# A change to a kernel

A Trainium2 kernel in Tile for eight cores. Each change is traced through the code before it is run; then its result is given, and at the end why.

## The inputs

From the reference program:

~~~python
D_MODEL = 1024
BATCH = 1
SEQ = 256
DEPTH = 2
N_MIXERS = 2
HEAD_DIM = 64
MIX_WIDTH = D_MODEL
MEM_HEADS = 4
MEM_WIDTH = MEM_HEADS * HEAD_DIM
TOK_WIDTH = MIX_WIDTH - MEM_WIDTH
MEM_LEN = 256
S5_GROUP_CH = 16
S5_GROUPS = TOK_WIDTH // S5_GROUP_CH
S5_STATE = 64
DT_MIN = 0.001
DT_MAX = 0.1
MOBA_HEADS = TOK_WIDTH // HEAD_DIM
MOBA_BLOCK = 256
MOBA_TOPK = 3
Q_CHUNK = 32
FFN_HIDDEN = -(-(8 * D_MODEL) // (3 * 256)) * 256
N_S5_LAYERS = (DEPTH + 1) // 2
N_MOBA_LAYERS = DEPTH // 2
RMS_EPS = 1e-6
NEG_INF = -1e30
kernel_name = "hybrid_s5_moba_memory_trunk"
~~~

The reference program's inputs, by name, type and shape, before any split over the cores:

~~~text
x: bfloat16 [1, 256, 1024]
mem: bfloat16 [1, 256, 1024]
mem_norm_g: bfloat16 [1024]
w_mem_kv: bfloat16 [1024, 512]
mix_norm_g: bfloat16 [2, 1024]
s5_w_in: bfloat16 [1, 1024, 1024]
s5_lambda_re: bfloat16 [1, 48, 64]
s5_lambda_im: bfloat16 [1, 48, 64]
s5_log_dt: bfloat16 [1, 48]
s5_b_re: bfloat16 [1, 48, 64, 16]
s5_b_im: bfloat16 [1, 48, 64, 16]
s5_c_re: bfloat16 [1, 48, 16, 64]
s5_c_im: bfloat16 [1, 48, 16, 64]
s5_d: bfloat16 [1, 768]
s5_w_glu: bfloat16 [1, 768, 768]
s5_b_glu: bfloat16 [1, 768]
moba_w_in: bfloat16 [1, 1024, 2560]
w_out: bfloat16 [2, 1024, 1024]
ffn_norm_g: bfloat16 [2, 1024]
w_gate: bfloat16 [2, 1024, 2816]
w_up: bfloat16 [2, 1024, 2816]
w_down: bfloat16 [2, 2816, 1024]
final_norm_g: bfloat16 [1024]
~~~

## The kernel

This version passes the check below. Parts that the changes do not touch are left out, as marked.

~~~python
import numpy as np
import concourse.bass as bass
import concourse.tile as tile
from concourse import mybir
from concourse.masks import make_identity
BF = mybir.dt.bfloat16
F16 = mybir.dt.float16
F32 = mybir.dt.float32
ALU = mybir.AluOpType
ACTF = mybir.ActivationFunctionType
AX = mybir.AxisListType
ET = mybir.EngineType
ALL = ("core_a", "core_b", "hbm")
GROUPS = [list(range(8))]
EPS = 1e-6
MAGIC = 12582912.0
TWO_PI = 6.283185307179586
# ... lines 18 to 23 stand in the diff
        "s5_b_re": (None, ALL, None, None),
        "s5_b_im": (None, ALL, None, None),
        "s5_c_re": (None, ALL, None, None),
        "s5_c_im": (None, ALL, None, None),
        "s5_d": (None, ALL),
        "s5_w_glu": (None, None, ALL),
# ... lines 30 to 57 left out
def kernel(tc, ins, outs):
    nc = tc.nc
    V, A, P, T, S = nc.vector, nc.scalar, nc.gpsimd, nc.tensor, nc.sync
    out = outs[0]
    core_tab = nc.inline_tensor(_core_table(), name="core_tab")
    lane_tab = nc.inline_tensor(_lane_table(), name="lane_tab")
    x = ins["x"][0]
    mem = ins["mem"][0]
    def after(dma, ins_):
        if ins_ is not None:
            tc.add_manual_dep(dma.ins, ins_.ins.name, mybir.DependencyInfo(mybir.DependencyClass.Sync, mybir.DependencyReason.DATA), reason="load pacing")
        return dma
# ... lines 70 to 74 left out
    ):
        def sb(shape, dt, name):
            return sp.tile(shape, dt, name=name)
        def rot(shape, dt, tag, bufs=2):
            return rp.tile(shape, dt, name=tag, tag=tag, bufs=bufs)
        def ps_mm(shape, name, dt=F32):
            return pp.tile(shape, dt, name=name, tag="mm", bufs=4)
        def ps_tp(shape, name, dt=BF):
            return pp.tile(shape, dt, name=name, tag="tp", bufs=3)
        def ps_sm(shape, name, dt=F32):
# ... lines 85 to 97 stand in the diff
        bglu = sb([96, 1], BF, "bglu")
        gfr = sb([4, 256], BF, "gfr")
        win = wp.tile([128, 8, 160], BF, name="win")
        wkv = wp.tile([128, 8, 96], BF, name="wkv")
        wglu = wp.tile([96, 8, 96], BF, name="wglu")
        wo = [wp.tile([128, 8, 128], BF, name=f"wo{l}") for l in range(2)]
        wgu = [wp.tile([128, 8, 2, 352], BF, name=f"wgu{l}") for l in range(2)]
        wd = [wp.tile([128, 3, 1024], BF, name=f"wd{l}") for l in range(2)]
        ctab = wp.tile([128, 202], F32, name="ctab")
# ... lines 107 to 179 stand in the diff
        P.iota(ntab[:, 0:4], [[-1, 4]], base=3, channel_multiplier=0, allow_small_or_imprecise_dtypes=True)
        P.iota(ntab[:, 4:9], [[1, 5]], base=0, channel_multiplier=0, allow_small_or_imprecise_dtypes=True)
        P.iota(ntab[:, 9:73], [[4, 64]], base=0, channel_multiplier=0, allow_small_or_imprecise_dtypes=True)
        gm = wp.tile([128, 2], F32, name="gm")
        V.memset(gm[:], 0.0)
# ... lines 185 to 188 left out
        mhalf = wp.tile([128, 2], F32, name="mhalf")
# ... lines 190 to 195 left out
        for ri in range(2):
# ... lines 197 to 199 left out
        sel4 = wp.tile([4, 128], BF, name="sel4")
        V.tensor_copy(sel4[:].rearrange("p (b q) -> p b q", b=4), ident[0:4, 0:4].unsqueeze(2).to_broadcast([4, 4, 32]))
        identh = wp.tile([128, 128], F16, name="identh")
        V.tensor_copy(identh[:], ident[:])
        nident = wp.tile([128, 128], F16, name="nident")
        V.tensor_scalar_mul(nident[:], ident[:], -1.0)
        identf = wp.tile([128, 128], F32, name="identf")
# ... lines 207 to 212 stand in the diff
        ag_s = [[sb([128, 8, 1], F32, f"ag_s{l}{h}") for h in range(2)] for l in range(3)]
# ... lines 214 to 220 stand in the diff
        ):
            sem_of = {id(t): s for t, s in zip(recvs, cc_.sems)}
            def gather(dst, src):
                s = sem_of[id(dst)]
                inc = cc_.remote_dma_broadcast_einops(dst[:], src, remote_sem=s, repeat="R p f -> S p R f")
                cc_.wait_inc(s, inc, acquire=[dst[:]])
            def alltoall(dst, src, pat, **kw):
                s = sem_of[id(dst)]
                inc = cc_.remote_dma_broadcast_einops(dst[:], src, remote_sem=s, rearrange=pat, **kw)
                cc_.wait_inc(s, inc, acquire=[dst[:]])
            def rstd_from(ss, r):
# ... lines 232 to 263 stand in the diff
            V.tensor_copy(lam[:].rearrange("p a b -> p (a b)"), rT[:])
            ld = sb([128, 2, 3], F32, "ld")
            V.tensor_tensor(ld[:], lam[:], dt[:].unsqueeze(1).to_broadcast([128, 2, 3]), op=ALU.mult)
            mag = sb([128, 3, 9], F32, "mag")
            V.tensor_tensor(mag[:], ld[:, 0, :].unsqueeze(2).to_broadcast([128, 3, 9]),
                            ntab[:, 0:9].unsqueeze(1).to_broadcast([128, 3, 9]), op=ALU.mult)
            A.activation(mag[:].rearrange("p a b -> p (a b)"), mag[:].rearrange("p a b -> p (a b)"), ACTF.Exp)
# ... lines 271 to 293 stand in the diff
            P.memset(m4[:, :, :, 0:1], 0.0)
            bd = sb([128, 2, 3, 32], BF, "bd")
            P.tensor_tensor(bd[:].rearrange("p r a (g c) -> p (r a) g c", g=2),
                            bc[:].rearrange("p r a c -> p (r a) c").unsqueeze(2).to_broadcast([128, 6, 2, 16]),
                            gm[:].unsqueeze(1).unsqueeze(3).to_broadcast([128, 6, 2, 16]), op=ALU.mult)
# ... lines 299 to 301 left out
            P.tensor_tensor(dsum[:], den[:, 0], den[:, 1], op=ALU.add)
            pw = sb([128, 2, 3, 9], F32, "pw")
            V.tensor_tensor(pw[:], tr[:], mag[:].unsqueeze(1).to_broadcast([128, 2, 3, 9]), op=ALU.mult)
            w1p = {}
            pairs = {"ir": (1, 0), "rr": (0, 0), "ii": (1, 1), "ri": (0, 1)}
# ... lines 307 to 324 stand in the diff
                wps = ps_mm([128, 3, 128], f"w1ps{ri}")
                for q in range(3):
                    T.matmul(wps[:, q], w1p[a][:, q].rearrange("p j c -> p (j c)"), identh[:], start=True, stop=False)
                    T.matmul(wps[:, q], w1p[b][:, q].rearrange("p j c -> p (j c)"), idn[:], start=False, stop=True)
                A.copy(w1[ri][:].rearrange("p a n -> p (a n)"), wps[:].rearrange("p a n -> p (a n)"))
            make_w1(0)
            make_w1(1)
            V.tensor_copy(cc[:, :, 1, :], cc[:, :, 0, :])
# ... lines 333 to 345 stand in the diff
            P.tensor_tensor(fq[:], nm[:], lp[:, 1:2].to_broadcast([128, 2, 3]), op=ALU.mult)
            ff = sb([128, 2, 3], F32, "ff")
            P.tensor_tensor(ff[:, 0], fp[:, 0], fq[:, 1], op=ALU.add)
            P.tensor_tensor(ff[:, 1], fp[:, 1], fq[:, 0], op=ALU.subtract)
            qa = sb([128, 2, 3, 5], F32, "qa")
            qb = sb([128, 2, 3, 5], F32, "qb")
            qn = sb([128, 2, 3, 5], F32, "qn")
            P.tensor_tensor(qa[:], pw[:, :, :, 4:9], ff[:, 0].unsqueeze(1).unsqueeze(3).to_broadcast([128, 2, 3, 5]), op=ALU.mult)
# ... lines 354 to 379 stand in the diff
                            gm[:].unsqueeze(1).unsqueeze(3).to_broadcast([128, 6, 2, 16]), op=ALU.mult)
            cw = {}
            def make_cw(key, eng):
                qr, cr = {"ii": (1, 1), "rr": (0, 0), "ri": (0, 1), "ir": (1, 0)}[key]
                cw[key] = sb([128, 3, 5, 32], F32, "cw_" + key)
                eng.tensor_tensor(cw[key][:], qn[:, qr].unsqueeze(3).to_broadcast([128, 3, 5, 32]),
# ... lines 386 to 417 stand in the diff
            ec = ek[:, 0].unsqueeze(1).to_broadcast([128, 2, 3, 64])
            es = ek[:, 1:3]
            f1 = lambda t: t[:].rearrange("p r a k -> p (r a k)")
            t1 = sb([128, 2, 3, 64], F32, "t1")
# ... lines 422 to 430 left out
            V.tensor_tensor(p1[:, :, :, 1:65], w[:], ec, op=ALU.mult)
            V.tensor_tensor(p2[:, :, :, 1:65], w[:], es, op=ALU.mult)
            for q in range(3):
                for ri in range(2):
                    for j in range(4):
                        T.matmul(tps[32 * j:32 * j + 32, q], bd[:, ri, q, :],
# ... lines 437 to 444 stand in the diff
                ks = slice(32 * h, 32 * h + 32)
                y = ps_mm([128, 128], f"y{h}")
                steps = [dtoe, toe, (0, p1, 0), (1, p1, 1), (1, p2, 0), (0, p2, 1)]
                for i in range(4):
                    for si, st in enumerate(steps):
                        for q in range(3):
                            o = y[32 * q:32 * q + 32, 32 * i:32 * i + 32]
                            if st is dtoe or st is toe:
                                T.matmul(o, st[:, q, 32 * i:32 * i + 32], U[:, q, h, :],
                                         start=(si == 0), stop=False, tile_position=(0, 32 * q))
                            else:
                                wi, src, part = st
                                T.matmul(o, cfa[wi][:, q, 4 + i, :], src[:, part, q, ks],
                                         start=False, stop=(si == 5), tile_position=(0, 32 * q))
                A.activation(y_own[h][:], y[0:96, :], ACTF.Gelu)
# ... lines 460 to 495 stand in the diff
                A.activation(pr[:, 0:nk], s_in, ACTF.Exp, bias=bias, scale=scale, accum_out=rs[:])
                V.reciprocal(rs[:], rs[:])
                V.tensor_scalar_mul(pr[:, 0:nk], pr[:, 0:nk], rs[:])
                return pr
            def flip(pr, nk, tag, ev):
                n = nk // 128
                tp = ps_tp([128, 2, 128], "tp_" + tag, F16)
                for k in range(n):
                    T.transpose(tp[:, k, :], pr[:, 128 * k:128 * k + 128], identh[:])
# ... lines 505 to 521 stand in the diff
                    T.matmul(z[:], wglu[:, k, :], ag_y[h][:, k, :], start=(k == 0), stop=(k == 7))
                th = rot([96, 128], F32, "th")
                A.activation(th[:], z[:], ACTF.Tanh, bias=bh[:], scale=0.5)
                pT = flip(prm0[h], 256, "m", V)
                mo = ps_mm([128, 128], f"mo{h}")
                for k in range(2):
                    T.matmul(mo[96:128, :], vm[:, k, :], pT[:, k, :], start=(k == 0), stop=(k == 1), tile_position=(0, 96))
# ... lines 529 to 535 stand in the diff
                for i, (lhs, rhs) in enumerate(terms):
                    T.matmul(acc[:], lhs, rhs, start=(i == 0), stop=False)
                for k in range(8):
                    T.matmul(acc[:], wo[l][:, k, :], ag_m[l][h][:, k, :], start=False, stop=(k == 7))
                return acc
            def share_x(acc, g, dst, l, h):
                snd = rot([128, 128], F16, "snd", 4)
                d = A.mul(snd[:], acc[:], g)
                gather(dst, snd[:])
                A.copy(hi[l][h][:], acc[:])
                sq = rot([128, 128], BF, "sq")
                V.tensor_tensor(sq[:], hi[l][h][:], hi[l][h][:], op=ALU.mult)
                ssp = ps_sm([128, 1], f"ssp{l}{h}")
                T.matmul(ssp[:], sq[:], ones1[:], start=True, stop=True)
# ... lines 550 to 556 stand in the diff
                ss = rot([128, 1], F32, "ss", 3)
                V.tensor_reduce(ss[:], src[:].rearrange("p r o -> p (r o)"), axis=AX.X, op=ALU.add)
                r = rot([128, 1], F32, "rcol", 3)
                rstd_from(ss[:], r[:])
# ... lines 561 to 580 left out
            def hid_T(hid):
                hT = rot([128, 3, 128], F16, "hT")
                tp = ps_tp([128, 2, 128], "tp_hid", F16)
# ... lines 584 to 590 left out
            def down(l, h, hT, extra=None):
                part = rot([128, 1024], F16, "part")
                for c in range(4):
# ... lines 594 to 596 left out
                    if extra is not None:
                        T.matmul(dn[:], extra, place[:, 2 * c:2 * c + 2].rearrange("p a q -> p (a q)"), start=False, stop=True)
                    if c % 2 == 0:
                        A.copy(part[:, 256 * c:256 * c + 256], dn[:])
                    else:
# ... lines 602 to 638 stand in the diff
                rq = rot([128, 2], F32, "rq")
                V.tensor_scalar_mul(rq[:, 0:1], r[:], -0.125)
                V.tensor_scalar_mul(rq[:, 1:2], r[:], 0.125)
                pj = ps_mm([128, 416], f"pj{h}")
                for k in range(8):
                    T.matmul(pj[:], xk(src, k), wmo[:, k, :], start=(k == 0), stop=(k == 7))
                qk = rot([128, 256], F16, "qk")
                V.tensor_scalar_mul(qk[:, 0:128], pj[:, 0:128], rq[:, 0:1])
# ... lines 647 to 652 stand in the diff
                V.tensor_copy(qT[h][:], tqk[:, 0])
                A.copy(kT[:, 128 * h:128 * h + 128], tqk[:, 1])
                tqm = ps_sm([64, 128], f"tqm{h}")
                T.transpose(tqm[:], qm[:], identf[:])
                qmT = rot([64, 128], F32, "qmT")
# ... lines 658 to 676 stand in the diff
                for a in range(2):
                    for k in range(h + 1):
                        T.matmul(ao[0:96, :], va[a][:, k, :], pts[a][:, k, :], start=(n == 0), stop=(n == 2 * h + 1))
                        n += 1
                pT = flip(prm, 256, "m", V)
                for k in range(2):
# ... lines 683 to 694 stand in the diff
            def last_b(h):
                x3 = ps_mm([128, 256], f"x3_{h}")
                for q in range(4):
                    T.matmul(x3[32 * q:32 * q + 32, :], selb[:], rs_1[h][:, 256 * q:256 * q + 256], start=True, stop=True, tile_position=(0, 32 * q))
                sq = rot([128, 256], BF, "sq3")
# ... lines 700 to 710 left out
                for q in range(4):
                    dst = out[0, 128 * h:128 * h + 128, 256 * q:256 * q + 256].rearrange("(r a j) f -> a j r f", r=2, j=4)
                    (S if q % 2 else A).dma_start(out=dst, in_=ag_o[h][32 * q:32 * q + 16].rearrange("a (j r) f -> a j r f", j=4))
            hid = gate_up(1, 0, ag_x[2][0], ag_s[2][0])
            last_a(0, hid)
            hid = gate_up(1, 1, ag_x[2][1], ag_s[2][1])
# ... lines 717 to 721 stand in the diff
~~~

## The check

Each version is built for the chip and then run in the instruction-level simulator with its race detector on. The run must end, and the outputs must be finite and agree with the reference within bounds. A version can fail by a data race, a semaphore race, a deadlock, NaN or inf, wrong values, a read of memory that it has not written, or a refusal by the build. The simulator fills memory that was never written with NaN and refuses most reads of bytes that still belong to an earlier tile. Tile gives a tile its slot at its first write; tiles of one tag take their slots in the order in which the code first writes them, while other ready work may be reordered; a deadlock over slots is found when the kernel is built.

## Change 1, to the kernel above

~~~diff
--- before.py
+++ after.py
@@ -18,6 +18,7 @@
 HT = ((0, 128), (128, 128), (256, 96))
 def input_shard_spec():
     return {
+        "mem": (None, ALL, None),
         "s5_lambda_re": (None, ALL, None),
         "s5_lambda_im": (None, ALL, None),
         "s5_log_dt": (None, ALL),
@@ -85,13 +86,11 @@
             return pp.tile(shape, dt, name=name, tag="sm", bufs=1)
         def kcols(w, start, n):
             return w.rearrange("(k p) n -> p k n", p=128)[:, :, bass.ds(start, n)]
-        x_sb = sb([128, 2, 1024], BF, "x_sb")
-        m_sb = sb([128, 2, 1024], BF, "m_sb")
+        xm = sb([64, 1024], BF, "xm")
+        xo = sb([128, 2, 128], BF, "xo")
         prow = sb([6, 128], BF, "prow")
         ldt = sb([2, 3], BF, "ldt")
-        grow = sb([16, 128], BF, "grow")
-        mrow = sb([8, 128], BF, "mrow")
-        frow = sb([2, 128], BF, "frow")
+        grow = sb([26, 128], BF, "grow")
         bc = sb([128, 2, 3, 16], BF, "bc")
         cc = sb([96, 2, 2, 64], BF, "cc")
         d_t = sb([32, 3], BF, "d_t")
@@ -107,73 +106,59 @@
         lane = wp.tile([128, 416], F32, name="lane")
         wmo = wp.tile([128, 8, 416], BF, name="wmo")
         gfin = wp.tile([128, 256], F32, name="gfin")
-        def load_x(h):
-            return x[128 * h:128 * h + 128, :].rearrange("(c j) n -> j c n", j=4)
-        S.dma_start(out=x_sb[:, 0, :], in_=load_x(0))
-        S.dma_start(out=ldt[:], in_=ins["s5_log_dt"][0].rearrange("(a b) -> b a", b=2))
-        S.dma_start(out=prow[0:3, :], in_=ins["s5_lambda_re"][0].rearrange("(a b) p -> a (b p)", b=2))
+        S.dma_start(out=xm[32:64, :], in_=mem)
+        A.dma_start(out=ldt[:], in_=ins["s5_log_dt"][0].rearrange("(a b) -> b a", b=2))
+        A.dma_start(out=prow[0:3, :], in_=ins["s5_lambda_re"][0].rearrange("(a b) p -> a (b p)", b=2))
         A.dma_start(out=prow[3:6, :], in_=ins["s5_lambda_im"][0].rearrange("(a b) p -> a (b p)", b=2))
-        A.dma_start(out=grow[:], in_=ins["mix_norm_g"].rearrange("l (k p) -> (l k) p", p=128))
+        A.dma_start(out=grow[0:16, :], in_=ins["mix_norm_g"].rearrange("l (k p) -> (l k) p", p=128))
         pid = nc.sync.partition_id()
+        S.dma_start(out=xm[0:32, :], in_=x.rearrange("(h c j) n -> h j c n", h=2, j=4)[bass.ds(pid // 4, 1), bass.ds(pid % 4, 1)].rearrange("a b c n -> (a b c) n"))
         warm = sb([128, 1], F32, "warm")
         V.memset(warm[:], 0.0)
         A.activation(warm[:], warm[:], ACTF.Exp)
+        A.dma_start(out=grow[16:24, :], in_=ins["mem_norm_g"].rearrange("(k p) -> k p", p=128))
+        A.dma_start(out=grow[24:26, :], in_=ins["ffn_norm_g"][:, :])
         for ri, sfx in enumerate(("re", "im")):
             A.dma_start(out=bc[:, ri], in_=ins["s5_b_" + sfx][0].rearrange("(a b) p c -> (b p) a c", b=2))
         S.dma_start(out=win[:, :, 0:96], in_=kcols(ins["s5_w_in"][0], pid * 96, 96))
-        S.dma_start(out=x_sb[:, 1, :], in_=load_x(1))
         for ri, sfx in enumerate(("re", "im")):
             S.dma_start(out=cc[:, ri, 0, :], in_=ins["s5_c_" + sfx][0].rearrange("g c p -> (g c) p"))
         S.dma_start(out=d_t[:], in_=ins["s5_d"][0].rearrange("(a q) -> q a", a=3))
-        S.dma_start(out=mrow[:], in_=ins["mem_norm_g"].rearrange("(k p) -> k p", p=128))
-        S.dma_start(out=m_sb[:], in_=mem.rearrange("(h p) n -> p h n", p=128))
+        S.dma_start(out=ctab[:], in_=core_tab[bass.ds(pid, 1), :].to_broadcast([128, 202]))
         S.dma_start(out=wkv[:, :, 0:64], in_=kcols(ins["w_mem_kv"], (pid // 2) * 64, 64))
+        S.dma_start(out=win[:, :, 96:160], in_=kcols(ins["s5_w_in"][0], (pid // 2) * 64 + 768, 64))
         S.dma_start(out=wkv[:, :, 64:96], in_=kcols(ins["w_mem_kv"], pid * 32 + 256, 32))
-        S.dma_start(out=win[:, :, 96:160], in_=kcols(ins["s5_w_in"][0], (pid // 2) * 64 + 768, 64))
-        S.dma_start(out=wglu[:], in_=ins["s5_w_glu"][0].rearrange("(k p) n -> p k n", p=96))
         S.dma_start(out=bglu[:], in_=ins["s5_b_glu"].rearrange("o n -> n o"))
-        S.dma_start(out=ctab[:], in_=core_tab[bass.ds(pid, 1), :].to_broadcast([128, 202]))
-        S.dma_start(out=frow[:], in_=ins["ffn_norm_g"][:, :])
-        def load_wo(l, dep=None):
-            after(S.dma_start(out=wo[l][0:96], in_=ins["w_out"][l, 0:768].rearrange("(k p) n -> p k n", p=96)), dep)
-            return after(S.dma_start(out=wo[l][96:128], in_=ins["w_out"][l, 768:1024].rearrange("(k p) n -> p k n", p=32)), dep)
-        def load_gu(l, q, dep=None):
-            i, hf = q // 2, q % 2
-            return after(S.dma_start(out=wgu[l][:, 4 * hf:4 * hf + 4, i, :],
-                                     in_=ins[("w_gate", "w_up")[i]][l].rearrange("(k p) n -> p k n", p=128)[:, 4 * hf:4 * hf + 4, :]), dep)
-        def load_wd(l, j, dep=None):
-            if j:
-                return after(S.dma_start(out=wd[l][0:96, 2, :], in_=ins["w_down"][l, 256:352, :]), dep)
-            return after(S.dma_start(out=wd[l][:, 0:2, :], in_=ins["w_down"][l, 0:256, :].rearrange("(j p) n -> p j n", p=128)), dep)
+        tail = [S.dma_start(out=wglu[:], in_=ins["s5_w_glu"][0].rearrange("(k p) n -> p k n", p=96))]
+        def paced(out_, in_):
+            tail.append(after(S.dma_start(out=out_, in_=in_), tail[-2] if len(tail) > 1 else None))
+        for h in range(2):
+            paced(xo[:, h, :], x[128 * h:128 * h + 128, bass.ds(pid * 128, 128)].rearrange("(c j) n -> j c n", j=4))
+        def load_wo(l):
+            paced(wo[l][0:96, 0:4], ins["w_out"][l, 0:384].rearrange("(k p) n -> p k n", p=96))
+            paced(wo[l][0:96, 4:8], ins["w_out"][l, 384:768].rearrange("(k p) n -> p k n", p=96))
+            paced(wo[l][96:128], ins["w_out"][l, 768:1024].rearrange("(k p) n -> p k n", p=32))
+        def load_gu(l):
+            for i in range(2):
+                for q in range(4):
+                    paced(wgu[l][:, 2 * q:2 * q + 2, i, :], ins[("w_gate", "w_up")[i]][l].rearrange("(k p) n -> p k n", p=128)[:, 2 * q:2 * q + 2, :])
+        def load_wd(l):
+            for j in range(2):
+                paced(wd[l][:, j, :], ins["w_down"][l, 128 * j:128 * j + 128, :])
+            paced(wd[l][0:96, 2, :], ins["w_down"][l, 256:352, :])
         load_wo(0)
-        g0 = load_gu(0, 0)
-        g1 = load_gu(0, 1)
-        g2 = load_gu(0, 2, g0)
-        g3 = load_gu(0, 3, g1)
-        load_wd(0, 0, g2)
-        load_wd(0, 1, g3)
+        paced(lane[:], lane_tab[:, :])
+        paced(gfr[:], ins["final_norm_g"].rearrange("(q n) -> q n", q=4))
+        load_gu(0)
+        load_wd(0)
         mw = ins["moba_w_in"][0]
-        def load_mo(part, dep=None):
-            o, n, st = ((0, 128, (pid + pid // 2) * 64), (128, 128, (pid + pid // 2) * 64 + 768),
-                        (256, 96, pid * 96 + 1536), (352, 64, (pid // 2) * 64 + 2304))[part]
-            after(S.dma_start(out=wmo[:, :, o:o + n], in_=kcols(mw, st, n)), dep)
-        def load_tabs(dep=None):
-            after(S.dma_start(out=lane[:], in_=lane_tab[:, :]), dep)
-            after(S.dma_start(out=gfr[:], in_=ins["final_norm_g"].rearrange("(q n) -> q n", q=4)), dep)
-        later = [
-            lambda d: load_mo(0, d),
-            lambda d: load_mo(1, d),
-            lambda d: (load_mo(2, d), load_mo(3, d)),
-            lambda d: (load_tabs(d), load_wo(1, d)),
-            lambda d: (load_gu(1, 0, d),),
-            lambda d: (load_gu(1, 1, d),),
-            lambda d: (load_gu(1, 2, d),),
-            lambda d: (load_gu(1, 3, d),),
-            lambda d: (load_wd(1, 0, d), load_wd(1, 1, d)),
-        ]
-        def next_load(dep):
-            if later:
-                later.pop(0)(dep)
+        for o, n, st in ((0, 128, (pid + pid // 2) * 64), (128, 128, (pid + pid // 2) * 64 + 768),
+                         (256, 96, pid * 96 + 1536), (352, 64, (pid // 2) * 64 + 2304)):
+            for q in range(2):
+                paced(wmo[:, 4 * q:4 * q + 4, o:o + n], kcols(mw, st, n)[:, 4 * q:4 * q + 4, :])
+        load_wo(1)
+        load_gu(1)
+        load_wd(1)
         ident = wp.tile([128, 128], BF, name="ident")
         make_identity(nc, ident[:])
         ntab = wp.tile([128, 73], F32, name="ntab")
@@ -207,6 +192,7 @@
         V.tensor_copy(identf[:], ident[:])
         rep32 = wp.tile([32, 4, 32], BF, name="rep32")
         V.tensor_copy(rep32[:], ident[0:32, 0:32].unsqueeze(1).to_broadcast([32, 4, 32]))
+        ag_h = [sb([128, 8, 256], F16, f"ag_h{i}") for i in range(2)]
         ag_y = [sb([96, 8, 128], F16, f"ag_y{h}") for h in range(2)]
         ag_m = [[sb([128, 8, 128], F16, f"ag_m{l}{h}") for h in range(2)] for l in range(2)]
         ag_x = [[sb([128, 8, 128], F16, f"ag_x{l}{h}") for h in range(2)] for l in range(3)]
@@ -214,7 +200,7 @@
         rs_0 = [sb([128, 8, 128], F16, f"rs_0{h}") for h in range(2)]
         rs_1 = [sb([128, 1024], F16, f"rs_1{h}") for h in range(2)]
         ag_o = [sb([128, 8, 256], BF, f"ag_o{h}") for h in range(2)]
-        recvs = ag_y + ag_m[0] + ag_m[1] + ag_x[0] + ag_x[1] + ag_x[2] + ag_s[0] + ag_s[1] + ag_s[2] + rs_0 + rs_1 + ag_o
+        recvs = ag_h + ag_y + ag_m[0] + ag_m[1] + ag_x[0] + ag_x[1] + ag_x[2] + ag_s[0] + ag_s[1] + ag_s[2] + rs_0 + rs_1 + ag_o
         with (
             tc.collective(replica_groups=GROUPS, shared_outs=[t[:] for t in recvs], sems=len(recvs)) as cc_,
             tc.manual_schedule(engines={ET.PE, ET.Activation, ET.DVE, ET.Pool}),
@@ -232,32 +218,12 @@
                 t = rot([128, 1], F32, "rstd_t", 4)
                 V.tensor_scalar(t[:], ss, 1.0 / 1024, EPS, ALU.mult, ALU.add)
                 P.tensor_tensor(r, t[:], mhalf[:, 0:1], op=ALU.pow)
-            def transposes(src, nm):
-                tps_ = [ps_tp([128, 4, 128], f"tp_{nm}{i}") for i in range(2)]
-                for k in range(8):
-                    T.transpose(tps_[k // 4][:, k % 4, :], src[:, 128 * k:128 * k + 128], ident[:])
-                return tps_
-            def evict(tp, dst, g, eng, i):
-                ks = slice(4 * i, 4 * i + 4)
-                if eng is A:
-                    for k in range(4):
-                        A.mul(dst[:, 4 * i + k, :], tp[i][:, k, :], g[:, 4 * i + k:4 * i + k + 1])
-                else:
-                    V.tensor_tensor(dst[:, ks, :], tp[i][:], g[:, ks].unsqueeze(2).to_broadcast([128, 4, 128]), op=ALU.mult)
-            rst_x = sb([128, 2], F32, "rst_x")
-            rst_m = sb([128, 2], F32, "rst_m")
-            ss_x = sb([128, 4], F32, "ss_x")
-            def sumsq(src, dst):
-                junk = rot([128, 1024], BF, "sq_junk")
-                A.activation(junk[:], src, ACTF.Square, accum_out=dst)
-            xT = [sb([128, 8, 128], F16, f"xT{h}") for h in range(2)]
             rT = ps_sm([128, 6], "rT", BF)
             dps = ps_mm([128, 3], "dps")
             T.matmul(dps[:], sel2[:], ldt[:], start=True, stop=True)
             T.transpose(rT[:], prow[:], ident[0:6, 0:6])
-            tpx = transposes(x_sb[:, 0, :], "x0")
-            gT = ps_mm([128, 16], "gT", BF)
-            T.transpose(gT[:], grow[:], ident[0:16, 0:16])
+            gT = ps_mm([128, 26], "gT", BF)
+            T.transpose(gT[:], grow[:], ident[0:26, 0:26])
             dt = sb([128, 3], F32, "dt")
             A.activation(dt[:], dps[:], ACTF.Exp)
             lam = sb([128, 2, 3], F32, "lam")
@@ -271,23 +237,34 @@
             thf = sb([128, 3], F32, "thf")
             V.tensor_scalar_mul(thf[:], ld[:, 1, :], 1.0 / TWO_PI)
             f2 = lambda t: t.rearrange("p a b c -> p (a b c)")
-            def phases(n0, n, nm):
+            def phases(n0, n, nm, E):
                 ph = sb([128, 2, 3, n], F32, nm)
                 phr = sb([128, 2, 3, n], F32, nm + "_r")
-                V.tensor_tensor(ph[:, 1], thf[:].unsqueeze(2).to_broadcast([128, 3, n]),
+                E.tensor_tensor(ph[:, 1], thf[:].unsqueeze(2).to_broadcast([128, 3, n]),
                                 ntab[:, n0:n0 + n].unsqueeze(1).to_broadcast([128, 3, n]), op=ALU.mult)
-                V.tensor_scalar_add(ph[:, 0], ph[:, 1], 0.25)
-                V.tensor_scalar(f2(phr[:]), f2(ph[:]), MAGIC, MAGIC, ALU.add, ALU.subtract)
-                V.tensor_tensor(f2(ph[:]), f2(ph[:]), f2(phr[:]), op=ALU.subtract)
+                E.tensor_scalar_add(ph[:, 0], ph[:, 1], 0.25)
+                E.tensor_scalar(f2(phr[:]), f2(ph[:]), MAGIC, MAGIC, ALU.add, ALU.subtract)
+                E.tensor_tensor(f2(ph[:]), f2(ph[:]), f2(phr[:]), op=ALU.subtract)
                 return ph
-            ph = phases(0, 9, "ph")
+            ssx = sb([64, 1], F32, "ssx")
+            junk = sb([64, 1024], BF, "junk")
+            A.activation(junk[:], xm[:], ACTF.Square, accum_out=ssx[:])
+            ph = phases(0, 9, "ph", V)
+            phb = phases(9, 64, "phb", P)
+            sin_warm = sb([128, 1], F32, "sin_warm")
             tr = sb([128, 2, 3, 9], F32, "tr")
             A.activation(f2(tr[:]), f2(ph[:]), ACTF.Sin, scale=TWO_PI)
-            gx = sb([128, 16], F32, "gx")
-            V.tensor_copy(gx[:], gT[:])
-            evict(tpx, xT[0], gx, V, 0)
-            evict(tpx, xT[0], gx, A, 1)
-            sumsq(x_sb[:, 0, :], ss_x[:, 0:1])
+            gx = sb([128, 27], F32, "gx")
+            V.tensor_copy(gx[:, 0:26], gT[:])
+            rxm = sb([64, 1], F32, "rxm")
+            V.tensor_scalar(ssx[:], ssx[:], 1.0 / 1024, EPS, ALU.mult, ALU.add)
+            P.tensor_tensor(rxm[:], ssx[:], mhalf[0:64, 0:1], op=ALU.pow)
+            xn = sb([64, 1024], F16, "xn")
+            V.tensor_scalar_mul(xn[:], xm[:], rxm[:])
+            xT = [sb([128, 8, 32], F16, f"xT{i}") for i in range(2)]
+            tpx = ps_tp([128, 8, 64], "tpx", F16)
+            for k in range(8):
+                T.transpose(tpx[:, k, :], xn[:, 128 * k:128 * k + 128], identh[0:64, 0:64])
             m4 = sb([128, 2, 3, 64], F32, "m4")
             for ri in range(2):
                 P.tensor_copy(m4[:, ri], mag[:, :, 8:9].to_broadcast([128, 3, 64]))
@@ -307,18 +284,22 @@
             def make_w1p(key):
                 ar, br = pairs[key]
                 w1p[key] = sb([128, 3, 4, 32], F16, "w1p_" + key)
-                (P if key == "ir" else V).tensor_tensor(
+                V.tensor_tensor(
                     w1p[key][:], pw[:, ar, :, 0:4].unsqueeze(3).to_broadcast([128, 3, 4, 32]),
                     bd[:, br].unsqueeze(2).to_broadcast([128, 3, 4, 32]), op=ALU.mult)
-            for key in ("ir", "rr", "ii", "ri"):
+            V.tensor_tensor(xT[0][:], tpx[:, :, 0:32], gx[:, 0:8].unsqueeze(2).to_broadcast([128, 8, 32]), op=ALU.mult)
+            gather(ag_h[0], xT[0][:].rearrange("p k c -> p (k c)"))
+            for key in ("rr", "ii", "ri", "ir"):
                 make_w1p(key)
+            for k in range(8):
+                A.mul(xT[1][:, k, :], tpx[:, k, 32:64], gx[:, 16 + k:17 + k])
+            gather(ag_h[1], xT[1][:].rearrange("p k c -> p (k c)"))
             V.reciprocal(dsum[:], dsum[:])
-            u = [None, None]
-            def project(h):
-                u[h] = ps_mm([128, 96], f"u{h}")
-                for k in range(8):
-                    T.matmul(u[h][:], xT[h][:, k, :], win[:, k, 0:96], start=(k == 0), stop=(k == 7))
-            project(0)
+            ek = sb([128, 3, 3, 64], F32, "ek")
+            A.activation(f2(ek[:, 0:2]), f2(phb[:]), ACTF.Sin, scale=TWO_PI)
+            A.activation(ek[:, 2].rearrange("p a n -> p (a n)"), phb[:, 1].rearrange("p a n -> p (a n)"), ACTF.Sin, scale=-TWO_PI)
+            gelu_warm = sb([128, 1], F32, "gelu_warm")
+            A.activation(gelu_warm[:], ek[:, 2, 2, 63:64], ACTF.Gelu)
             w1 = [sb([128, 3, 128], F16, f"w1_{ri}") for ri in range(2)]
             def make_w1(ri):
                 a, b, idn = (("rr", "ii", nident), ("ri", "ir", identh))[ri]
@@ -333,13 +314,29 @@
             cps = ps_tp([128, 2, 96], "cps")
             for ri in range(2):
                 T.transpose(cps[:, ri], cc[:, ri].rearrange("p d q -> p (d q)"), ident[0:96, 0:96])
-            tpx1 = transposes(x_sb[:, 1, :], "x1")
+            dcol_ps = ps_sm([128, 3], "dcol_ps")
+            T.matmul(dcol_ps[:], rep32[:].rearrange("p a b -> p (a b)"), d_t[:], start=True, stop=True)
+            dcol = sb([128, 3], F32, "dcol")
+            A.copy(dcol[:], dcol_ps[:])
+            dtoe = sb([128, 3, 128], BF, "dtoe")
+            for q in range(3):
+                A.mul(dtoe[:, q], ident[:], dcol[:, q:q + 1])
+            def hx(i, k, a, b):
+                return ag_h[i][:, a:b, 32 * k:32 * k + 32]
+            U = sb([128, 3, 2, 32], F16, "U")
+            ups = ps_mm([128, 3, 2, 32], "ups")
+            for q in range(3):
+                for k in range(8):
+                    rhs4 = ag_h[0][:, :, 32 * k:32 * k + 32].rearrange("p (h j) c -> p h j c", h=2)
+                    for j in range(4):
+                        T.matmul(ups[32 * j:32 * j + 32, q], win[:, k, 32 * q:32 * q + 32], rhs4[:, :, j, :],
+                                 start=(k == 0), stop=(k == 7), tile_position=(0, 32 * j))
+            A.copy(U[:].rearrange("p q h c -> p (q h c)"), ups[:].rearrange("p q h c -> p (q h c)"))
             lp = sb([128, 2, 3], F32, "lp")
             nm = sb([128, 2, 3], F32, "nm")
             P.tensor_scalar_add(nm[:, 0], pw[:, 0, :, 5], -1.0)
             P.tensor_copy(nm[:, 1], pw[:, 1, :, 5])
             P.tensor_tensor(lp[:], lam[:], dsum[:].unsqueeze(1).to_broadcast([128, 2, 3]), op=ALU.mult)
-            rstd_from(ss_x[:, 0:1], rst_x[:, 0:1])
             fp = sb([128, 2, 3], F32, "fp")
             fq = sb([128, 2, 3], F32, "fq")
             P.tensor_tensor(fp[:], nm[:], lp[:, 0:1].to_broadcast([128, 2, 3]), op=ALU.mult)
@@ -354,26 +351,6 @@
             P.tensor_tensor(qb[:], pw[:, :, :, 4:9], ff[:, 1].unsqueeze(1).unsqueeze(3).to_broadcast([128, 2, 3, 5]), op=ALU.mult)
             P.tensor_tensor(qn[:, 0], qa[:, 0], qb[:, 1], op=ALU.subtract)
             P.tensor_tensor(qn[:, 1], qa[:, 1], qb[:, 0], op=ALU.add)
-            ek = sb([128, 3, 3, 64], F32, "ek")
-            phb = phases(9, 64, "phb")
-            A.activation(f2(ek[:, 0:2]), f2(phb[:]), ACTF.Sin, scale=TWO_PI)
-            A.activation(ek[:, 2].rearrange("p a n -> p (a n)"), phb[:, 1].rearrange("p a n -> p (a n)"), ACTF.Sin, scale=-TWO_PI)
-            ue = sb([128, 3, 2, 32], F16, "ue")
-            U = sb([128, 3, 2, 32], F16, "U")
-            V.tensor_scalar_mul(ue[:, :, 0, :], u[0][:].rearrange("p (q c) -> p q c", q=3), rst_x[:, 0:1])
-            evict(tpx1, xT[1], gx, V, 0)
-            evict(tpx1, xT[1], gx, V, 1)
-            sumsq(x_sb[:, 1, :], ss_x[:, 1:2])
-            gelu_warm = sb([128, 1], F32, "gelu_warm")
-            A.activation(gelu_warm[:], ek[:, 2, 2, 63:64], ACTF.Gelu)
-            dcol_ps = ps_sm([128, 3], "dcol_ps")
-            T.matmul(dcol_ps[:], rep32[:].rearrange("p a b -> p (a b)"), d_t[:], start=True, stop=True)
-            dcol = sb([128, 3], F32, "dcol")
-            A.copy(dcol[:], dcol_ps[:])
-            dtoe = sb([128, 3, 128], BF, "dtoe")
-            for q in range(3):
-                A.mul(dtoe[:, q], ident[:], dcol[:, q:q + 1])
-            project(1)
             cd = sb([128, 2, 3, 32], BF, "cd")
             V.tensor_tensor(cd[:].rearrange("p r a (g c) -> p (r a) g c", g=2),
                             cps[:].rearrange("p r (a g c) -> p (r a) g c", g=2, a=3),
@@ -386,32 +363,32 @@
                                   cd[:, cr].unsqueeze(2).to_broadcast([128, 3, 5, 32]), op=ALU.mult)
             make_cw("ii", P)
             make_cw("rr", V)
-            rstd_from(ss_x[:, 1:2], rst_x[:, 1:2])
             make_cw("ri", P)
-            make_cw("ir", P)
-            place = sb([128, 8, 128], BF, "place")
-            P.tensor_tensor(place[:], ident[:].unsqueeze(1).to_broadcast([128, 8, 128]), ctab[:, 2:10].unsqueeze(2).to_broadcast([128, 8, 128]), op=ALU.mult)
-            V.tensor_scalar_mul(ue[:, :, 1, :], u[1][:].rearrange("p (q c) -> p q c", q=3), rst_x[:, 1:2])
-            V.transpose(U[:].rearrange("p q h c -> p (q h c)"), ue[:].rearrange("p q h c -> p (q h c)"))
+            make_cw("ir", V)
             v = [ps_mm([128, 2, 3, 64], f"v{sw}") for sw in range(2)]
             for sw in range(2):
                 for ri in range(2):
                     for q in range(3):
                         T.matmul(v[sw][:, ri, q], w1[ri ^ sw][:, q], U[:, q].rearrange("p h c -> p (h c)"), start=True, stop=True)
-            sc8 = sb([128, 2], F32, "sc8")
-            V.tensor_scalar_mul(sc8[:], rst_x[:], 0.125)
             bh = sb([96, 1], F32, "bh")
             V.tensor_scalar_mul(bh[:], bglu[:], 0.5)
-            mT = [sb([128, 8, 128], F16, f"mT{h}") for h in range(2)]
-            gTm = ps_sm([128, 10], "gTm", BF)
-            T.transpose(gTm[:, 0:8], mrow[:], ident[0:8, 0:8])
-            T.transpose(gTm[:, 8:10], frow[:], ident[0:2, 0:2])
-            gm8 = sb([128, 11], F32, "gm8")
-            A.copy(gm8[:, 0:10], gTm[:])
-            tpm0 = transposes(m_sb[:, 0, :], "m0")
-            evict(tpm0, mT[0], gm8, A, 0)
-            evict(tpm0, mT[0], gm8, A, 1)
-            sumsq(m_sb[:, 0, :], ss_x[:, 2:3])
+            qm_ps = ps_mm([64, 256], "qm_ps")
+            for k in range(8):
+                T.matmul(qm_ps[:], win[:, k, 96:160], hx(0, k, 0, 8), start=(k == 0), stop=(k == 7))
+            qm0 = sb([64, 256], F32, "qm0")
+            A.mul(qm0[:], qm_ps[:], 0.125)
+            kvp = ps_mm([96, 256], "kvp")
+            for k in range(8):
+                T.matmul(kvp[:], wkv[:, k, :], hx(1, k, 0, 8), start=(k == 0), stop=(k == 7))
+            km = sb([64, 256], F32, "km")
+            A.copy(km[:], kvp[0:64, :])
+            vT = sb([96, 256], F16, "vT")
+            A.copy(vT[64:96, :], kvp[64:96, :])
+            vps = ps_tp([128, 2, 32], "vps", F16)
+            for t in range(2):
+                T.transpose(vps[:, t], vT[64:96, 128 * t:128 * t + 128], identh[64:96, 64:96])
+            vm = sb([128, 2, 32], F16, "vm")
+            A.copy(vm[:].rearrange("p a n -> p (a n)"), vps[:].rearrange("p a n -> p (a n)"))
             V.tensor_tensor(cfa[0][:, :, 3:8, :], cw["rr"][:], cw["ii"][:], op=ALU.subtract)
             toe = sb([128, 3, 128], F16, "toe")
             tps = ps_tp([128, 3, 128], "tps", F32)
@@ -437,8 +414,6 @@
                                  cfa[ri][:, q, 3 - j:7 - j, :].rearrange("p a c -> p (a c)"),
                                  start=(ri == 0), stop=(ri == 1), tile_position=(0, 32 * j))
             A.copy(toe[:].rearrange("p a n -> p (a n)"), tps[:].rearrange("p a n -> p (a n)"))
-            tpm1 = transposes(m_sb[:, 1, :], "m1")
-            sumsq(m_sb[:, 1, :], ss_x[:, 3:4])
             y_own = [sb([96, 128], F16, f"y_own{h}") for h in range(2)]
             yh = [sb([96, 128], F16, f"yh{h}") for h in range(2)]
             def emit_y(h):
@@ -460,36 +435,10 @@
                 gather(ag_y[h], y_own[h][:])
             emit_y(0)
             emit_y(1)
-            j8 = sb([128, 8], F32, "j8")
-            V.tensor_tensor_reduce(j8[:], gx[:, 8:16], ctab[:, 2:10], 1.0, 0.0, ALU.mult, ALU.add, gm8[:, 10:11])
-            km = sb([64, 256], F32, "km")
-            vm = sb([128, 2, 32], F16, "vm")
-            qm0 = sb([64, 256], F32, "qm0")
-            kv = [None, None]
-            evict(tpm1, mT[1], gm8, V, 0)
-            evict(tpm1, mT[1], gm8, V, 1)
-            for h in range(2):
-                rstd_from(ss_x[:, 2 + h:3 + h], rst_m[:, h:h + 1])
-                P.tensor_scalar_mul(yh[h][:], y_own[h][:], 0.5)
             exp_warm = sb([96, 1], F32, "exp_warm")
             A.activation(exp_warm[:], y_own[1][:, 0:1], ACTF.Exp, scale=0.0)
-            qm_ps = ps_mm([64, 256], "qm_ps")
-            for h in range(2):
-                for k in range(8):
-                    T.matmul(qm_ps[:, 128 * h:128 * h + 128], win[:, k, 96:160], xT[h][:, k, :], start=(k == 0), stop=(k == 7))
-            A.copy(qm0[:], qm_ps[:])
-            def mem_kv(h):
-                kv[h] = ps_mm([128, 96], f"kv{h}")
-                for k in range(8):
-                    T.matmul(kv[h][:], mT[h][:, k, :], wkv[:, k, :], start=(k == 0), stop=(k == 7))
-                kt = rot([128, 64], F32, "kt")
-                V.tensor_scalar_mul(kt[:], kv[h][:, 0:64], rst_m[:, h:h + 1])
-                ktp = ps_mm([64, 128], f"ktp{h}")
-                T.transpose(ktp[:], kt[:], identf[:])
-                V.tensor_copy(km[:, 128 * h:128 * h + 128], ktp[:])
-                V.tensor_scalar_mul(vm[:, h, :], kv[h][:, 64:96], rst_m[:, h:h + 1])
-            mem_kv(0)
-            mem_kv(1)
+            place = sb([128, 8, 128], BF, "place")
+            P.tensor_tensor(place[:], ident[:].unsqueeze(1).to_broadcast([128, 8, 128]), ctab[:, 2:10].unsqueeze(2).to_broadcast([128, 8, 128]), op=ALU.mult)
             def softmax_T(s_in, nk, bias, scale, tag, ev):
                 pr = rot([128, 256], F16, "pr_" + tag)
                 rs = rot([128, 1], F32, "rs_" + tag)
@@ -505,17 +454,31 @@
                 pT = rot([128, 2, 128], F16, "pT_" + tag)
                 (A.copy if ev is A else ev.tensor_copy)(pT[:, 0:n].rearrange("p a q -> p (a q)"), tp[:, 0:n].rearrange("p a q -> p (a q)"))
                 return pT
-            def mem_softmax(qm, tag, scale=None):
+            def mem_scores(qm, tag):
                 s = ps_mm([128, 256], "ms_" + tag)
                 for i in range(2):
                     T.matmul(s[:, 128 * i:128 * i + 128], qm, km[:, 128 * i:128 * i + 128], start=True, stop=True)
+                return s
+            def mem_softmax(s):
                 nmax = rot([128, 1], F32, "mmax")
                 V.reduce_max(nmax[:], s[:], axis=AX.X, negate=True)
-                if scale is not None:
-                    V.tensor_tensor(nmax[:], nmax[:], scale, op=ALU.mult)
-                return softmax_T(s[:], 256, nmax[:], 1.0 if scale is None else scale, "m", V)
+                return softmax_T(s[:], 256, nmax[:], 1.0, "m", V)
             mix = [[sb([128, 128], F16, f"mix{l}{h}") for h in range(2)] for l in range(2)]
-            prm0 = [mem_softmax(qm0[:, 128 * h:128 * h + 128], f"l0{h}", sc8[:, h:h + 1]) for h in range(2)]
+            prm0 = [mem_softmax(mem_scores(qm0[:, 128 * h:128 * h + 128], f"l0{h}")) for h in range(2)]
+            for h in range(2):
+                V.tensor_scalar_mul(yh[h][:], y_own[h][:], 0.5)
+            j8 = sb([128, 8], F32, "j8")
+            V.tensor_tensor_reduce(j8[:], gx[:, 8:16], ctab[:, 2:10], 1.0, 0.0, ALU.mult, ALU.add, gx[:, 26:27])
+            alibi = []
+            for a in range(2):
+                it = sb([128, 256], F32, f"alibi{a}")
+                V.tensor_scalar_mul(it[:], lane[:, 160:416], ctab[:, a:a + 1])
+                alibi.append(it)
+            selb = sb([128, 32], F16, "selb")
+            V.tensor_copy(selb[:], lane[:, 0:32])
+            gps = ps_mm([128, 256], "gps")
+            T.matmul(gps[:], sel4[:], gfr[:], start=True, stop=True)
+            V.tensor_copy(gfin[:], gps[:])
             for h in range(2):
                 z = ps_mm([96, 128], f"z{h}")
                 for k in range(8):
@@ -529,7 +492,6 @@
                 A.copy(mix[0][h][96:128, :], mo[96:128, :])
                 d = V.scalar_tensor_tensor(mix[0][h][0:96, :], th[:], 1.0, yh[h][:], ALU.add, ALU.mult)
                 gather(ag_m[0][h], mix[0][h][:])
-                next_load(d)
             hi = [[sb([128, 128], F16, f"hi{l}{h}") for h in range(2)] for l in range(3)]
             def out_proj(l, h, terms):
                 acc = ps_mm([128, 128], f"x1_{l}{h}")
@@ -550,7 +512,6 @@
                 ssc = rot([128, 1], F32, "ssc", 4)
                 V.tensor_copy(ssc[:], ssp[:])
                 gather(ag_s[l][h], ssc[:])
-                next_load(d)
             def xk(src, k):
                 return src[:, k, :]
             def norm_of(src):
@@ -602,37 +563,25 @@
                         d = V.tensor_copy(part[:, 256 * c:256 * c + 256], dn[:])
                 return part, d
             for h in range(2):
-                share_x(out_proj(0, h, [(x_sb[:, h, 128 * k:128 * k + 128], place[:, k, :]) for k in range(8)]), gm8[:, 8:9], ag_x[0][h], 0, h)
+                share_x(out_proj(0, h, [(xo[:, h, :], ident[:])]), gx[:, 24:25], ag_x[0][h], 0, h)
             def ffn0_a(h):
                 hid = gate_up(0, h, ag_x[0][h], ag_s[0][h])
                 part, d = down(0, h, hid_T(hid))
                 alltoall(rs_0[h], part[:].rearrange("p (r f) -> p r f", r=8), "R p S f -> S p R f")
-                next_load(d)
             def ffn0_b(h):
                 acc = ps_mm([128, 128], f"x2_{h}")
                 T.matmul(acc[:], identh[:], hi[0][h][:], start=True, stop=False)
                 for k in range(8):
                     T.matmul(acc[:], rs_0[h][:, k, :], identh[:], start=False, stop=(k == 7))
-                share_x(acc, gm8[:, 10:11], ag_x[1][h], 1, h)
+                share_x(acc, gx[:, 26:27], ag_x[1][h], 1, h)
             ffn0_a(0)
             hid1 = gate_up(0, 1, ag_x[0][1], ag_s[0][1])
             ffn0_b(0)
             part, d = down(0, 1, hid_T(hid1))
             alltoall(rs_0[1], part[:].rearrange("p (r f) -> p r f", r=8), "R p S f -> S p R f")
-            next_load(d)
-            alibi = []
-            for a in range(2):
-                it = sb([128, 256], F32, f"alibi{a}")
-                V.tensor_scalar_mul(it[:], lane[:, 160:416], ctab[:, a:a + 1])
-                alibi.append(it)
-            selb = sb([128, 32], F16, "selb")
-            V.tensor_copy(selb[:], lane[:, 0:32])
             qT = [sb([128, 128], F16, f"qT{h}") for h in range(2)]
             kT = sb([128, 256], F16, "kT")
             va = [sb([128, 2, 96], F16, f"va{a}") for a in range(2)]
-            gps = ps_mm([128, 256], "gps")
-            T.matmul(gps[:], sel4[:], gfr[:], start=True, stop=True)
-            V.tensor_copy(gfin[:], gps[:])
             def attend(h):
                 src = ag_x[1][h]
                 r = norm_of(ag_s[1][h])
@@ -647,6 +596,8 @@
                 A.mul(qk[:, 128:256], pj[:, 128:256], r[:])
                 qm = rot([128, 64], F32, "qm")
                 A.mul(qm[:], pj[:, 352:416], rq[:, 1:2])
+                for a in range(2):
+                    V.scalar_tensor_tensor(va[a][:, h, :], pj[:, 256:352], r[:], ctab[:, 10 + 96 * a:106 + 96 * a], ALU.mult, ALU.mult)
                 tqk = ps_tp([128, 2, 128], f"tqk{h}", F16)
                 T.transpose(tqk[:, 0], qk[:, 0:128], identh[:])
                 T.transpose(tqk[:, 1], qk[:, 128:256], identh[:])
@@ -658,19 +609,18 @@
                 A.copy(qmT[:], tqm[:])
                 nk = 128 * (h + 1)
                 prs = []
-                ss_ = []
+                s_ = ps_mm([128, 2, 256], f"s{h}")
                 for a in range(2):
-                    s = ps_mm([128, 256], f"s{h}{a}")
-                    T.matmul(s[:, 0:nk], qT[h][64 * a:64 * a + 64, :], kT[64 * a:64 * a + 64, 0:nk], start=True, stop=True)
-                    ss_.append(s)
+                    T.matmul(s_[:, a, 0:nk], qT[h][64 * a:64 * a + 64, :], kT[64 * a:64 * a + 64, 0:nk], start=True, stop=True)
+                sm = mem_scores(qmT[:], f"l1{h}")
+                if h == 0:
+                    ffn0_b(1)
                 for a in range(2):
                     sbs = rot([128, 256], F32, "sbs")
                     mn = rot([128, 1], F32, "mn")
-                    V.tensor_tensor_reduce(sbs[:, 0:nk], ss_[a][:, 0:nk], alibi[a][:, 256 - nk:256], 1.0, 3e38, ALU.add, ALU.min, mn[:])
+                    V.tensor_tensor_reduce(sbs[:, 0:nk], s_[:, a, 0:nk], alibi[a][:, 256 - nk:256], 1.0, 3e38, ALU.add, ALU.min, mn[:])
                     prs.append(softmax_T(sbs[:, 0:nk], nk, mn[:], -1.0, f"h{a}", V))
-                for a in range(2):
-                    V.scalar_tensor_tensor(va[a][:, h, :], pj[:, 256:352], r[:], ctab[:, 10 + 96 * a:106 + 96 * a], ALU.mult, ALU.mult)
-                prm = mem_softmax(qmT[:], f"l1{h}")
+                prm = mem_softmax(sm)
                 pts = [flip(prs[a], nk, f"h{a}", V if a else A) for a in range(2)]
                 ao = ps_mm([128, 128], f"ao{h}")
                 n = 0
@@ -683,12 +633,10 @@
                     T.matmul(ao[96:128, :], vm[:, k, :], pT[:, k, :], start=(k == 0), stop=(k == 1), tile_position=(0, 96))
                 d = V.tensor_copy(mix[1][h][:], ao[:])
                 gather(ag_m[1][h], mix[1][h][:])
-                next_load(d)
             attend(0)
-            ffn0_b(1)
             attend(1)
             for h in range(2):
-                share_x(out_proj(1, h, [(identh[:], hi[1][h][:])]), gm8[:, 9:10], ag_x[2][h], 2, h)
+                share_x(out_proj(1, h, [(identh[:], hi[1][h][:])]), gx[:, 25:26], ag_x[2][h], 2, h)
             def last_a(h, hid):
                 part, _ = down(1, h, hid_T(hid), hi[2][h][:])
                 alltoall(rs_1[h], part[:], "R (S a) f -> S (R a) f", sizes={"a": 16})
@@ -717,5 +665,3 @@
             last_b(0)
             last_a(1, hid)
             last_b(1)
-            while later:
-                next_load(None)
~~~

### Trace

**Step 1. Hunks in order.**
- Shard spec: "mem" is split by row over eight cores.
- Tiles: `x_sb`, `m_sb`, `mrow`, `frow` go; `xm` [64,1024], `xo` [128,2,128] and `grow` [26,128] come.
- Loads: `later`/`next_load` go; `paced` chains each load to the one two back.
- `ag_h`: two new receive tiles [128,8,256] F16, each with a semaphore through `recvs`.
- `transposes`, `evict`, `sumsq`, `rst_x` go; `gT` widens to 26 columns.
- `phases` takes an engine; `phb` moves to Pool. `xm` is normalised, transposed and gathered.
- `ups` is built straight from `ag_h`; the old `ue`/`V.transpose` goes.
- `kvp`, `vT`, `vps` replace `mem_kv`.
- `mem_scores` is split from `mem_softmax`; `gx[:, 26:27]` replaces `gm8`.
- `attend`: one tile `s_` [128,2,256] replaces two tiles `s`; `ffn0_b(1)` moves inside; `va` is computed earlier.

**Step 2. Does `xm` hold the right tokens?** With pid=0, x gives h=0, j=0, tokens 4c. With pid=5, h=1, j=1, tokens 128+4c+1. With pid=7, h=1, j=3. Each is 32 rows, for `xm[0:32]`. `mem` is [32,1024] per core, for `xm[32:64]`. All 64 rows are written before `A.activation(junk[:], xm[:], ...)`.

`ssx` gets 64 sums, `rxm` is the power of the mean, and `xn` is row-scaled. `mhalf` is made earlier; its fill is in left-out lines. `sin_warm` is never accessed.

**Step 3. Gains.** `grow` rows 0:16, 16:24 and 24:26 are all loaded, then transposed by `ident[0:26, 0:26]`. `gx[:, 0:26]` is copied from `gT`. Layer 0 uses 0:8, memory uses `16 + k`, which runs from 16 to 23, and FFN gains are 24 and 25. Column 26 is written by `tensor_tensor_reduce(j8...)` before `ffn0_b` reads it. No column is read unwritten.

**Step 4. Gathers.** `tpx` is [128,8,64] F16, 1024 bytes, one bank; eight transposes read the same rows 0 to 63, with aligned 64-element runs. `xT[i]` is [128,8,32], flattened to 256, matching `ag_h[i]`'s last dimension in "R p f -> S p R f". Each destination has its own entry in `sem_of`. Both sources depend only on local work, so no core needs a peer's receipt before it can send. No cycle there.

**Step 5. `ups`.** Output is 3·2·32·4 = 768 bytes in one bank. For q=0, k=0, the four j start in quadrants 0, 32, 64, 96. The loop reaches k=7 before q=1 starts. Could q=1's `start` break q=0's sums? The zero region is bank × quadrant and q=0 is finished, so only bits clear, as the Trainium skill's PSUM page says. All four j use the full 128 rows and different column tiles, which that page allows in one bank. `rhs4[:, :, j, :]` gives [128,2,32], equal to the output. U's rows are 32j plus channel, its free order q, h, c: the layout the old 32×32 transpose made. The removed `rst_x` scale is already in `xn`.

**Step 6. Memory path.** `hx(0, k, 0, 8)` is 8×32 = 256 columns in order h, j, c, the order of the old j-major rows. `qm0` carries 0.125, so `mem_softmax` with scale 1.0 agrees. `kvp` is [96,256] F32, 1024 bytes. `vT[64:96]` is written and only those rows are read. Both `vps` transposes start at row 64, so they share a row tile, and each writes 32 F16 columns. `vm` follows. Token order along memory is the same in `km` and `vm`.

**Step 7. PSUM slots.** Tag "mm", four slots, first writes: dps, gT, w1ps0, w1ps1, ups, v0, v1, qm_ps, kvp, y0. `ups` takes dps's slot after the `dt` read; v0 takes gT's after `gx`; v1 and qm_ps take the w1ps slots after their copies; kvp takes ups's after U; y0 takes v0's, whose readers are in left-out lines but precede y's operands. "tp" runs tpx, cps, vps, tps: tps reuses tpx after the `xT` evictions. Nothing printed waits backwards.

**Step 8. Layer 0 residual and loads.** `xo.T @ ident` gives this core's 128 features by 128 tokens, what the selection by `place` gave. `place` is still made before `down` uses it with `extra`. `lane` and `gfr` have loads traced before their reads. The `paced` edges only point back. Space: `ag_h` adds 8192 bytes per partition, but the removed `x_sb` and `m_sb` alone are 8192, and the old `xT`/`mT` shrink, so no growth.

**Step 9. `ffn0_b(1)` inside `attend(0)`.** Live "mm" tiles are pj, s_, sm, x2_1: four. `ao` needs a fifth, and pj's readers (`qk`, `qm`, `va`) now all precede it. `ssp` needs the one "sm" slot; `tqm` is released by `A.copy(qmT[:], tqm[:])`, already issued. `rs_0[1]` was sent before `attend(0)`. `attend(1)` still finds `ag_x[1][1]` gathered beforehand. This move closes.

**Step 10. `s_`.** Size 2·256·4 = 2048 bytes: exactly one bank. The writers are
`T.matmul(s_[:, a, 0:nk], qT[h][64 * a:64 * a + 64, :], kT[64 * a:64 * a + 64, 0:nk], start=True, stop=True)`.

Clearing of bits is harmless: each is a single overwrite at columns 0:128 and 256:384 for h=0. But what of the rows? For a=0 the operands start at partition 0 with K=64; for a=1 at partition 64 with K=64. Row position follows the operands' start partition, so these are row tiles 0 and 64. Both outputs cover partitions 0 to 127, all four quadrants of the same bank.

The Trainium skill's PSUM page says different row tiles cannot access one PSUM bank at the same time, software must keep them apart, and such writes raise the collision error. Its TensorE page says matmuls in distinct row groups run concurrently, starting about 4 ns apart. Does anything between them order completion? They are consecutive in the loop on one queue, with no reader or semaphore between. Tile gives two TensorE instructions queue order only, explicitly not enough across row tiles. The old `s{h}{a}` tiles had two banks. For h=1, nk=256, the pair repeats. The hazard stands.

**Step 11. Other same-bank pairs.** `mem_scores` uses rows 0:64 for both halves; `ao` uses 128 rows throughout; `tqk` uses 128 rows; `vps` only row 64. `s_` is the sole pair across row tiles.

**Step 12. Weighing.** The rest of the rewrite closes on printed lines, with the left-out ones unknown. The unordered pair into `s_`'s bank is met on every schedule, first in `attend(0)`. The forecast is a PSUM bank conflict, counted as a data race; the remaining doubt is whether the detector models row tiles.

Verdict before the run: it fails with a data race (chance of passing: 14 in 100).

### Result

The version failed with a data race.

~~~text
concourse.bass_interp.WorkerRaceCondition: Worker process crashed during simulation: 1 (exit code 1), 2 (exit code 1), 3 (exit code 1), 4 (exit code 1), 5 (exit code 1), 6 (exit code 1), 7 (exit code 1), 8 (exit code 1)
Worker 1 raised bass_rust.PsumBankConflict: PSUM bank conflict (core 0): PE WRITE(s0_1102) and the earlier PE WRITE(s0_1102) both use PSUM bank 2, partitions 0-31, and nothing orders them: the earlier instruction is PE instruction #933 and engine PE is only synchronized with PE instructions through #930. PSUM collision: two Tensor Engine matmuls from different row tiles (stationary operands at SBUF partitions 0 and 64, tiling mode 64x128) write the same PSUM bank quadrant (partitions 0-127 and 0-127) without ordering. The PE array runs different row tiles of one tiling mode concurrently; on tr [cut]
Prior Instruction I-1103 :  PE Matmult wait:S[Activation_88]>=54 out=[dt.float32@s0_1102_set:[[512, 128], [1, 128]]] in=[dt.float16@kT_1065_set:[[256, 64], [1, 128]], dt.float16@qT0_1063_set:[[128, 64], [1, 128]]] start_tensor_calc=True stop_tensor_calc=True tile_size=(64, 128) tile_position=(0, 0) ldweights=False  layer=timed_kernel
Current Instruction I-1104 :  PE Matmult out=[dt.float32@s0_1102_set+256:[[512, 128], [1, 128]]] in=[dt.float16@kT_1065_set+16384:[[256, 64], [1, 128]], dt.float16@qT0_1063_set+8192:[[128, 64], [1, 128]]] start_tensor_calc=True stop_tensor_calc=True tile_size=(64, 128) tile_position=(64, 0) ldweights=False  layer=timed_kernel
Prior Instruction Traceback:
File "kernel.py", line 636, in kernel
attend(0)
File "kernel.py", line 614, in attend
T.matmul(s_[:, a, 0:nk], qT[h][64 * a:64 * a + 64, :], kT[64 * a:64 * a + 64, 0:nk], start=True, stop=True)
~~~

## Trying a fix

Step 10 found it. Bank 2 is tile `s_` (`s0_1102`) in `attend(0)`; I-1103 and I-1104 are `a=0` and `a=1`, stationary at partitions 0 and 64; PE was synchronized only through #930, before #933. Each head needs its own bank. Step 11's other pairs hold.

~~~diff
--- before.py
+++ after.py
@@ -610,7 +610,7 @@
                 nk = 128 * (h + 1)
                 prs = []
-                s_ = ps_mm([128, 2, 256], f"s{h}")
+                s_ = [ps_mm([128, 256], f"s{h}{a}") for a in range(2)]
                 for a in range(2):
-                    T.matmul(s_[:, a, 0:nk], qT[h][64 * a:64 * a + 64, :], kT[64 * a:64 * a + 64, 0:nk], start=True, stop=True)
+                    T.matmul(s_[a][:, 0:nk], qT[h][64 * a:64 * a + 64, :], kT[64 * a:64 * a + 64, 0:nk], start=True, stop=True)
                 sm = mem_scores(qmT[:], f"l1{h}")
                 if h == 0:
@@ -619,5 +619,5 @@
                     sbs = rot([128, 256], F32, "sbs")
                     mn = rot([128, 1], F32, "mn")
-                    V.tensor_tensor_reduce(sbs[:, 0:nk], s_[:, a, 0:nk], alibi[a][:, 256 - nk:256], 1.0, 3e38, ALU.add, ALU.min, mn[:])
+                    V.tensor_tensor_reduce(sbs[:, 0:nk], s_[a][:, 0:nk], alibi[a][:, 256 - nk:256], 1.0, 3e38, ALU.add, ALU.min, mn[:])
                     prs.append(softmax_T(sbs[:, 0:nk], nk, mn[:], -1.0, f"h{a}", V))
                 prm = mem_softmax(sm)
~~~

Two live tiles never share a bank, so the two row tiles write apart. The pool stays at four "mm" slots. In `attend(0)`, `pj`, two score tiles and `sm` fill them; `x2_1` waits for `pj`, whose readers `qk`, `qm` and `va` are already issued, and `ao` can take the slot of `x2_1`, whose readers in `share_x` are also earlier. No slot waits backwards. The remaining risk is a second fault after this point, in values or in the later gathers. Chance of passing: 86 in 100.

The patched version passed the check.

The run confirms that with one score tile per head the check passes, the moved `ffn0_b(1)` included; the patched version was not run on a chip. The patch cures the fault: the two row tiles now write different banks. It gives up the single shared tile `s_`, so `x2_1` is a fifth "mm" tile beside four slots and has to wait for a slot.

## Why change 1 failed

The deciding rule stands in the Trainium skill's PSUM page: different row tiles may not write one bank at the same time, and software must keep them apart. Queue order on TensorE does not do that. Before the change each head had its own tile, `s = ps_mm([128, 256], f"s{h}{a}")`, and two live tiles never share a bank.

A chip would be harmed: the same page measures error 1004 for such writes at four or more fp32 columns, and these have 128. The failing run stopped before the h=1 pair.

The trace in hindsight. Step 10 decided it. Recounting agrees elsewhere: `ups` is 768 bytes, `ag_h` adds 8192, the removed `x_sb` and `m_sb` hold 8192, and four "mm" tiles are live in step 9. In the patched version `x2_1` makes a fifth, and the build finds no deadlock over slots.

Step 2 left the fill of `mhalf`, and step 7 the readers of `v0`, to left-out lines. The patched version keeps everything outside the score tiles. Its pass therefore shows for the simulator that the moved `ffn0_b(1)`, the gathers, the slots and the memory path work together; no run tested one of them alone. The failing run settles the doubt in step 12: the detector does model row tiles. No second fault was named.

To carry over. When a change puts the outputs of several matmuls into one PSUM bank, compare the start partitions of the operands of every matmul that writes it. Writers in different row tiles of one tiling mode collide in any quadrant of the bank that both write, even on disjoint columns, unless something orders them.
